# A change to a kernel

A Trainium2 kernel in raw Bass. Each change is traced through the code before it is run; then its result is given, and at the end why.

## The inputs

From the reference program:

~~~python
D_MODEL = 1024
BATCH = 1
SEQ = 256
DEPTH = 1
EPS = 1e-6
GRID_W = 64
D_MIX = D_MODEL
GLA_HEADS = 4
GLA_DK = 64
GLA_DV = 128
GLA_KEY_WIDTH = GLA_HEADS * GLA_DK
GLA_WIDTH = GLA_HEADS * GLA_DV
GLA_GATE_RANK = 16
GLA_GATE_NORM = 16.0
GLA_CHUNK = 64
ATT_HEADS = 8
ATT_KV_HEADS = 2
ATT_HEAD_DIM = 64
ATT_WIDTH = ATT_HEADS * ATT_HEAD_DIM
ATT_KV_WIDTH = ATT_KV_HEADS * ATT_HEAD_DIM
Q_BLOCK = 128
ROPE_THETA = 10000.0
N_GROUPS = 8
EXPERTS_PER_GROUP = 8
N_EXPERTS = N_GROUPS * EXPERTS_PER_GROUP
TOP_K = 2
D_EXPERT = 512
MOE_BLOCK = 128
IN_SIZES = (GLA_KEY_WIDTH, GLA_KEY_WIDTH, GLA_WIDTH, GLA_WIDTH,
            GLA_GATE_RANK, GLA_GATE_RANK,
            ATT_WIDTH, ATT_KV_WIDTH, ATT_KV_WIDTH)
D_IN = 2336
N_MEM = 256
NORM_EPS = 1e-6
NEG_INF = -1e30
MIX_WIDTH = D_MODEL
MOBA_WIDTH = MIX_WIDTH // 2
RET_WIDTH = MIX_WIDTH - MOBA_WIDTH
MOBA_HEAD_DIM = 64
MOBA_HEADS = MOBA_WIDTH // MOBA_HEAD_DIM
MOBA_BLOCK = 256
MOBA_TOPK = 3
MOBA_Q_BLOCK = 32
def setup_inputs(seed=0):
    out = dict(first_inputs(seed))
    for name, value in second_inputs(seed + 1).items():
        if name != "x":
            out[name + "_2"] = value
    return out
def setup_inputs(seed=0):
    import zlib
    import numpy as np
    out = dict(_drawn_inputs(seed))
    spreads = {}
    factors = {'gla_up_fwd_bias': 2.936,
     'gla_out_gain': 3.78,
     'q_norm_gain': 2.859,
     'k_norm_gain': 2.768,
     'b_group': 4.863,
     'b_expert': 5.897,
     'att_out_gain': 4.025,
     'norm2_gain': 2.816}
    for name, (base, spread) in spreads.items():
        noise = np.random.default_rng([zlib.crc32(name.encode()), seed]).standard_normal(out[name].shape)
        drawn = base * np.exp(spread * noise) if base else spread * noise
        out[name] = __import__('jax').numpy.asarray(drawn.astype(out[name].dtype))
    for name, factor in factors.items():
        out[name] = (out[name] * factor).astype(out[name].dtype)
    return out
~~~

## The kernel

This version passes the check below. Parts that the changes do not touch are left out, as marked.

~~~python
from contextlib import ExitStack
import numpy as np
import concourse.bass as bass
from concourse import mybir
F32 = mybir.dt.float32
I32 = mybir.dt.int32
ALU = mybir.AluOpType
ACT = mybir.ActivationFunctionType
AX = mybir.AxisListType
P = 128
SEQ, D = 256, 1024
TT = SEQ // P
KD = D // P
EPS = 1e-6
GLA_H, GLA_DK, GLA_DV, GLA_CHUNK, GLA_RANK = 4, 64, 128, 64, 16
GATE_NORM = 16.0
GQA_H, GQA_KV, HD = 8, 2, 64
NG, EPG, NE, F_EXP = 8, 8, 64, 512
# ... lines 19 to 24 left out
POST_SLOTS = (2, 3, 4, 5, 0)
# ... lines 26 to 37 left out
RING, SLOT = 6, 4096
TOK = 32
BATCH = 4
NB = NE // BATCH
MAX_ROUNDS = SEQ // TOK
# ... lines 43 to 46 left out
PRE_UNITS = 8
FAR = 4096.0
GQA_PAIRS = [(0, 2), (1, 3), (4, 6), (5, 7)]
MOE_UNITS = [(part, q) for q in range(BATCH) for part in ("gate", "up", "down")]
assert len(MOE_UNITS) == 2 * RING
def shape_constants():
# ... lines 53 to 56 left out
    half = GLA_CHUNK // 2
# ... lines 58 to 61 left out
    cols = {
# ... lines 63 to 68 left out
        "rounds": np.tile(TOK * np.arange(1, MAX_ROUNDS), (P, 1)),
# ... lines 70 to 83 left out
    at, n = {}, 0
    for name, a in cols.items():
        at[name] = (n, n + a.shape[1])
# ... lines 87 to 110 left out
def build(nc, t_in, consts, out):
    c1_at, c2_at = consts["c1_at"], consts["c2_at"]
    with ExitStack() as ctx:
# ... lines 114 to 152 left out
        def S(name):
            name = counted.get(name, (name,))[0]
            if name not in sems:
                sems[name] = ctx.enter_context(nc.semaphore(name))
            return sems[name]
        def at(name, value):
            _, base, stride = counted.get(name, (name, 0, 1))
            return S(name), base + stride * value
# ... lines 161 to 167 left out
        big = sb("big", 6144)
# ... lines 169 to 175 left out
        stat = sb("stat", 128)
# ... lines 177 to 183 left out
        ident = C1("ident")
        bank = [ctx.enter_context(nc.psum_tensor(f"bank{i}", [P, 512], F32)) for i in range(8)]
# ... lines 186 to 190 left out
        proj = big[:, 0:TT * D_IN].rearrange("p (t c) -> p t c", t=TT)
# ... lines 192 to 205 left out
        small = big[:, TT * D_IN:6144]
# ... lines 207 to 219 left out
        negmax = stat[:, 64:80]
        esum = stat[:, 80:96]
        ersum = stat[:, 96:112]
        cut_at = [0]
        def cut(n):
            cut_at[0] += n
            return big[:, cut_at[0] - n:cut_at[0]]
        w_route = aux[:, 6144:6144 + KD * 72].rearrange("p (k e) -> p k e", k=KD)
        b_route = aux[:, 6720:6792]
        y_batch = cut(D)
        temps_at = [0]
        def temp(n):
            temps_at[0] += n
            return y_batch[:, temps_at[0] - n:temps_at[0]]
        logits = temp(2 * 72).rearrange("p (t e) -> p t e", t=TT)
        rt = [temp(128).rearrange("p (t e) -> p t e", t=TT) for _ in range(3)]
        r8 = [temp(16).rearrange("p (t e) -> p t e", t=TT) for _ in range(6)]
        rg = [temp(16).rearrange("p (t e) -> p t e", t=TT) for _ in range(4)]
        rs = [temp(TT) for _ in range(12)]
        picked = cut(2 * NE).rearrange("p (t e) -> p t e", t=TT)
        gate_of = cut(2 * NE).rearrange("p (t e) -> p t e", t=TT)
        place = cut(TT * (NE + BATCH)).rearrange("p (t e) -> p t e", t=TT)
# ... lines 242 to 252 stand in the diff
        proj2 = big[:, :].rearrange("p (t c) -> p t c", t=TT)
        xn_flat = xn[:, :, :].rearrange("p t d -> p (t d)")
        c_kT = aux[:, 4096:6144].rearrange("p (k s) -> p k s", k=KD)
        c_v = aux[:, 0:2048].rearrange("p (t d) -> p t d", t=TT)
        mem = row_gain
        cv_weights = [aux[:, k * D:(k + 1) * D] for k in range(4)] + [xT_[:, 0:D], xT_[:, D:2 * D], mix_[:, 0:D], mix_[:, D:2 * D]]
        CV_COLS = CK_COLS = D // NB
# ... lines 260 to 266 left out
        in2_scale = stat[:, 112:114]
# ... lines 268 to 285 left out
        c_qT = big[:, 0:2048].rearrange("p (k s) -> p k s", k=KD)
        ffT = big[:, 0:KF * SEQ].rearrange("p (k s) -> p k s", k=KF)
# ... lines 288 to 290 left out
        down_V, down_Q, down_R = row_gain[:, 1, 0:512], row_gain[:, 1, 512:1024], big[:, 5632:6144]
# ... lines 292 to 295 left out
        P4_PARTS = [(DOWN_BANK["P4"], slice(0, 256)), (bank[7], slice(256, 512))]
        LAST_PARTS = [slice(512, 1024), slice(0, 256), slice(256, 512)]
# ... lines 298 to 308 left out
        for u, c in enumerate(IN2_UNITS):
# ... lines 310 to 322 left out
        for n, kn in enumerate(DOWN_UNITS):
# ... lines 324 to 339 left out
        def down_parts(n):
# ... lines 341 to 343 left out
            rows = [down_S[n][:, P * h * i:P * h * (i + 1)].rearrange("p (k s) -> p k s", k=h) for i in range(4)]
            act_rows = [[ffT[:, 4 * n + h * j:4 * n + h * (j + 1), t * P:(t + 1) * P] for j in range(2)] for t in range(TT)]
            return w, sums, rows, act_rows
# ... lines 347 to 356 left out
        def _(sp):
            for t in range(TT):
                sp.dma_start(x[:, t, :], x_rows[:, t, :]).then_inc(S(f"x_in{t}"), 16)
            for g, (c, n) in enumerate(IN_UNITS):
                src = chunks(t_in["w_in"][0])[:, :, c:c + n]
                dst = slot(g)[:, 0:KD * n].rearrange("p (k c) -> p k c", k=KD)
                if g == 0:
                    sp.dma_start(dst[:, 0:4, :], src[:, 0:4, :]).then_inc(S("w1_first"), 16)
                    sp.dma_start(dst[:, 4:8, :], src[:, 4:8, :]).then_inc(S("w1_in0"), 16)
                else:
                    sp.dma_start(dst, src).then_inc(S(f"w1_in{g}"), 16)
# ... lines 368 to 372 left out
            def moe_load(u, expert):
                part, _ = MOE_UNITS[u]
                w = t_in["w_" + part][0, expert].rearrange("e (p k) c -> p (e k c)", p=P)
                sp.dma_start(slot(PRE_UNITS + u), w).then_inc(S(f"moe_in{u % RING}"), 16)
            def last_load(expert):
                w = t_in["w_down"][0, expert].rearrange("e (p k) c -> p (e k c)", p=P)
                dst, h = slot(PRE_UNITS + 2 * RING - 1), SLOT // 2
                sp.dma_start(dst[:, 0:h], w[:, 0:h]).then_inc(S(f"moe_in{RING - 1}"), 16)
                sp.dma_start(dst[:, h:], w[:, h:]).then_inc(S("moe_half"), 16)
            def moe_slot_free(u, done):
                part, q = MOE_UNITS[u - RING]
                n = done + q + 1 if u >= RING else done - BATCH + q + 1
                sp.wait_ge(*at({"gate": "moe_g", "up": "moe_gu", "down": "moe_d"}[part], n))
            def experts_of(b, u):
                return bass.ds(b * BATCH + MOE_UNITS[u][1], 1)
            rows = chunks(t_in["w_ckv_2"][0])
            def resident(dst, k, n, c, signal):
                sp.dma_start(dst.rearrange("p (k c) -> p k c", k=n), rows[:, k:k + n, c:c + D]).then_inc(S(signal), 16)
# ... lines 391 to 429 left out
            rounds = sp.value_load(rounds_i[0:1, 0:1], min_val=1, max_val=MAX_ROUNDS)
# ... lines 431 to 438 left out
            for u, (src, view, signal, value) in enumerate(post):
                if u < POST_RING:
                    part, q = MOE_UNITS[RING + (POST_SLOTS[u] - G2) % RING]
                    sp.wait_ge(S("moe_d" if part == "down" else "moe_gu"), rounds * NE + (q + 2 - BATCH))
                else:
                    sp.wait_ge(*at(post[u - POST_RING][2], post[u - POST_RING][3]))
                dst = view(post_slot(u))
                if isinstance(src, tuple):
                    for w in range(2):
                        sp.dma_start(dst[:, :, w, :], src[w]).then_inc(S(f"w2_in{u % POST_RING}"), 16)
                else:
                    h = src.shape[1] // 2
                    sp.dma_start(dst[:, 0:h, :], src[:, 0:h, :]).then_inc(S(f"w2_in{u % POST_RING}"), 16)
                    sp.dma_start(dst[:, h:, :], src[:, h:, :]).then_inc(S(f"w2_in{u % POST_RING}"), 16)
# ... lines 453 to 457 left out
        def _(pool):
            def load(dst, src, name):
                pool.dma_start(dst, src).then_inc(S(name), 16)
# ... lines 461 to 474 left out
            def rstd(name, n, width, col, ready):
                pool.wait_ge(*at(f"{name}_ss", ready))
                pool.tensor_scalar(stat[:, col:col + n], stat[:, col:col + n], 1.0 / width, EPS, ALU.mult,
                                   ALU.add).then_inc(S("pool_chain"), 1)
# ... lines 479 to 513 left out
            pool.tensor_tensor(r8[4], r8[1], rs[5].unsqueeze(2).to_broadcast([P, TT, EPG]), ALU.mult).then_inc(S("pool_chain"), 1)
            pool_chain[0] += 1
            pool.wait_ge(*at("pool_chain", pool_chain[0]))
            pool.tensor_tensor(gate_of.rearrange("p t (g e) -> p t g e", g=NG), rg[2].unsqueeze(3).to_broadcast([P, TT, NG, EPG]),
                               r8[4].unsqueeze(2).to_broadcast([P, TT, NG, EPG]), ALU.mult).then_inc(S("gates"), 1)
# ... lines 519 to 542 left out
            pool.tensor_tensor(stat[:, 117:118], stat[:, 114:115], stat[:, 115:116], ALU.add).then_inc(S("pool_chain"), 1)
            pool.wait_ge(*at("pool_chain", pool_chain[0] + 1))
            pool.tensor_scalar(stat[:, 117:118], stat[:, 117:118], 1.0, EPS, ALU.mult, ALU.add).then_inc(S("pool_chain"), 1)
            pool.wait_ge(*at("pool_chain", pool_chain[0] + 2))
            pool.wait_ge(*at("last_ss", 3))
            pool.tensor_tensor(stat[:, 116:117], stat[:, 116:117], stat[:, 117:118], ALU.add).then_inc(S("pool_chain"), 1)
            pool.wait_ge(*at("pool_chain", pool_chain[0] + 3))
            pool.tensor_tensor(stat[:, 57:58], stat[:, 116:117], C1("neghalf", 0, 1), ALU.pow).then_inc(S("of_rstd"), 1)
        @block.tensor
        def _(pe):
# ... lines 553 to 596 left out
            def cross_attention(lag):
# ... lines 598 to 607 left out
                def turn(n):
# ... lines 609 to 655 left out
            for t in range(TT):
                pe.wait_ge(*at(f"x_in{t}", 16))
                transposes("n1", x, t, 4 + 2 * t)
                if t == 0:
                    pe.wait_ge(*at("firstgain_in", 16))
                    pe.transpose(bank[3][:, 0:KD], gain_rows[0:KD, :], ident[0:KD, 0:KD]).then_inc(S("colgain_tp"), 1)
# ... lines 662 to 668 left out
            pe.transpose(bank[7][:, 0:7 * KD], gain_rows, ident[0:7 * KD, 0:7 * KD]).then_inc(S("colgain_tp"), 1)
# ... lines 670 to 860 left out
            pe.matmul(bank[3][:, 0:NE], C1("ones"), picked[:, 0, :], start=True, stop=False).then_inc(S("place_mm"), 1)
            pe.matmul(bank[7][:, 0:NE], C1("ones"), picked[:, 0, :], start=True, stop=False)
            keep_clock(8, 4)
            pe.wait_ge(*at("picked", 2))
            pe.matmul(bank[3][:, 0:NE], C1("before"), picked[:, 1, :], start=False, stop=True).then_inc(S("place_mm"), 1)
# ... lines 866 to 871 stand in the diff
                    for t in range(TT):
                        i = pe.matmul(bank[2 + half][:, (k % 4) * P:(k % 4 + 1) * P], xn[:, t, k * P:(k + 1) * P],
                                      sel[:, t, :], start=(t == 0), stop=(t == TT - 1))
                i.then_inc(S("moe_xg_mm"), 1)
            for half in range(2):
                gather(0, half)
            pe.wait_ge(*at("rounds_ready", 1))
            rounds = pe.value_load(rounds_i[0:1, 0:1], min_val=1, max_val=MAX_ROUNDS)
            with pe.Fori(0, rounds) as c, pe.Fori(0, NB) as b:
                it = c * NB + b
                def arrive(part, q):
                    u = MOE_UNITS.index((part, q))
                    pe.wait_ge(*at(f"moe_in{u % RING}", it * 32 + 16 * (u // RING + 1)))
                def hidden(part, q, dst, signal):
                    arrive(part, q)
                    w = slot(PRE_UNITS + MOE_UNITS.index((part, q))).rearrange("p (k c) -> p k c", k=KD)
                    for k in range(KD):
                        if (part, q, k) == ("gate", 0, 4):
                            pe.wait_ge(*at("moe_xg_v", it + 1))
                        for j in range(4):
                            i = pe.matmul(dst[TOK * j:TOK * (j + 1), 0:P], xg[:, k, TOK * q:TOK * (q + 1)],
                                          w[:, k, j * P:(j + 1) * P], start=(k == 0), stop=(k == KD - 1),
                                          tile_position=(0, TOK * j))
                    i.then_inc(S(signal), 1)
                def memory_rows(q):
                    t, keys = q % 2, q // 2
                    weights, n, c = (ck_weights, CK_COLS, P + t * CK_COLS) if keys else (cv_weights, CV_COLS, t * CV_COLS)
                    if q == 0:
                        pe.wait_ge(*at("cvw_in", 48))
                        pe.wait_ge(*at("moe_v_ev", it + 1))
# ... lines 902 to 906 left out
                def down(q):
                    arrive("down", q)
                    w = slot(PRE_UNITS + MOE_UNITS.index(("down", q))).rearrange("p (k c) -> p k c", k=4)
                    pe.wait_ge(*at("moe_hT", it * BATCH + q + 1))
                    if q >= 2:
                        pe.wait_ge(*at("moe_y_a", it * (2 * BATCH) + 2 * q - 2))
                        pe.wait_ge(*at("moe_y_v", it * (2 * BATCH) + 2 * q - 2))
                    for k in range(4):
                        if (q, k) == (BATCH - 1, 2):
                            pe.wait_ge(*at("moe_half", it * 16 + 16))
                        for m in range(4):
                            i = pe.matmul(bank[6 + q % 2][TOK * m:TOK * (m + 1), 0:SEQ],
# ... lines 919 to 956 stand in the diff
                post_wait(pe, g)
                linear(name, T, lhsT, u, unit_of(g))
            def out_linear(name, T, g, next_T):
                for t in range(TT):
                    wait_T(T, t)
                    for u in range(2):
                        if t == 0:
                            post_wait(pe, g + u)
# ... lines 965 to 971 stand in the diff
                    post_wait(pe, u)
                    w = unit_of(u)
                    for t in range(TT):
                        if u == 0:
                            wait_T("pm", t)
# ... lines 977 to 989 left out
            pe.wait_ge(S("moe_v_ev"), rounds * NB + 1)
            for part, steps in enumerate((11, 11)):
                if part == 1:
                    pe.wait_ge(*at("ck_ev", 2))
                for half in range(2):
                    for j in range(2):
                        for t in range(TT):
                            i = pe.transpose(bank[6 + half][:, j * SEQ + t * P:j * SEQ + (t + 1) * P],
                                             moe_k[:, t, (4 * part + 2 * half + j) * P:(4 * part + 2 * half + j + 1) * P], ident)
# ... lines 999 to 1001 left out
            for w, c0 in enumerate((C_MQ, C_MK)):
                for r in range(4):
                    for t in range(TT):
                        i = pe.transpose(bank[2 + 2 * w + r // 2][:, (r % 2) * SEQ + t * P:(r % 2) * SEQ + (t + 1) * P],
                                         proj2[:, t, c0 + r * P:c0 + (r + 1) * P], ident)
# ... lines 1007 to 1022 left out
            def moba_turn(n):
# ... lines 1024 to 1026 left out
                for c in range(4):
                    i = pe.transpose(bank[4][:, c * P:(c + 1) * P], m_probs[:, n % 2, c * P:(c + 1) * P], ident)
# ... lines 1029 to 1046 left out
            def mix2_transposes(t):
                pe.wait_ge(*at("mix2_n", t + 1))
                for k in range(4):
                    i = pe.transpose(bank[4 + 2 * t + k // 2][:, (k % 2) * P:(k % 2 + 1) * P], mix[:, t, 512 + k * P:512 + (k + 1) * P], ident)
# ... lines 1051 to 1070 left out
            for n in range(8):
# ... lines 1072 to 1079 left out
                if n == 5:
                    pe.wait_ge(*at("rope", 2))
                    for w, c0 in enumerate((C_RQ, C_RK)):
# ... lines 1083 to 1103 left out
            for t in range(TT):
                pe.wait_ge(*at(f"in2_ev{t}", 6))
                pe.wait_ge(*at("moba_o", t + 1))
                for u in range(2):
# ... lines 1108 to 1111 left out
                    product("out2", xT, u, t, unit_of(6 + u), third=(lambda: transposes("pc", xn, 0)) if (t, u) == (1, 1) else None,
                            rows=mix2_rows)
# ... lines 1114 to 1212 left out
            for part in range(2):
                down_product(4, "P4", part, part + 1)
                down_product(5, "P4", part, part + 1).then_inc(S("down_fin"), 1)
        @block.scalar
        def _(act):
# ... lines 1218 to 1230 left out
            def evac_T(name, gain=None, dst=xT, tiles=range(TT), b0=(4, 6)):
                for t in tiles:
# ... lines 1233 to 1236 left out
                    else:
                        for k in range(4):
                            i = A(dst[:, k, t * P:(t + 1) * P], src[:, k * P:(k + 1) * P], ACT.Copy,
# ... lines 1240 to 1244 left out
            for r, name in enumerate(("g_pre_mix_2", "g_mem_2", "g_pre_cross_2", "g_pre_ffn_2",
# ... lines 1246 to 1253 left out
            def in_evac(u):
                c, n = IN_UNITS[u]
                act.wait_ge(*at("in_mm", 2 * u + 1))
                A(proj[:, 0, c:c + n], bank[0][:, 0:n], ACT.Copy, scale=stat[:, 0:1]).then_inc(S("in_ev0"), 1)
# ... lines 1258 to 1287 left out
            A(gqT[:, :, :].rearrange("p r s -> p (r s)"), bank[5][:, :], ACT.Copy, scale=GLA_DK ** -0.5
              ).then_inc(S("gqkT"), 1)
            act.wait_ge(*at("gqa_tp", 1))
            for r in range(2):
                A(gqa_qT[:, 2 * r:2 * r + 2, :].rearrange("p r s -> p (r s)"), bank[2 + r][:, :], ACT.Copy,
                  scale=HD ** -0.5).then_inc(S("gqa_T"), 1)
            def gqa_exp(n):
# ... lines 1295 to 1297 left out
                for j, h in enumerate(GQA_PAIRS[n % 4]):
# ... lines 1299 to 1302 left out
            def gla_copies(t):
                act.wait_ge(*at("gla_o", t + 1))
                for odd in range(2):
                    src = bank[6 + odd][:, 0:2 * P].rearrange("p (r d) -> p r d", r=2)
                    for dst, f, name in ((o_gla[:, t, :], ACT.Copy, "gla_oc"), (gate_tmp[:, 1, t, :], ACT.Square, "gla_sq")):
                        A(dst.rearrange("p (r o d) -> p r o d", r=2, o=2)[:, :, odd, :], src, f).then_inc(S(name), 1)
# ... lines 1309 to 1329 left out
            for t in range(TT):
# ... lines 1331 to 1334 left out
                A(xn[:, t, :].rearrange("p (k q) -> p q k", k=KD), x[:, t, :].rearrange("p (q k) -> p q k", k=KD), ACT.Copy,
                  scale=stat[:, 4 + t:5 + t]).then_inc(S("n2_n"), 1)
# ... lines 1337 to 1341 left out
            def gathered(it):
                act.wait_ge(*at("moe_xg_mm", it * 2 + 1))
                for k in range(4):
                    i = A(xg[:, k, :], bank[2][:, k * P:(k + 1) * P], ACT.Copy, scale=moe_gain[:, k:k + 1])
                i.then_inc(S("moe_xg_a"), 1)
            gathered(0)
            act.wait_ge(*at("rounds_ready", 1))
            rounds = act.value_load(rounds_i[0:1, 0:1], min_val=1, max_val=MAX_ROUNDS)
# ... lines 1350 to 1356 stand in the diff
                    homes = [(home, kept.rearrange("p (t c) -> p t c", t=TT)) for home, kept in homes]
                    if q == 2:
                        act.wait_ge(*at("cvw_in", 48))
                        act.wait_ge(*at("ckw_in", 96))
                        for home, kept in homes:
                            A(kept, home, ACT.Copy)
                    act.wait_ge(*at("moe_g", it * BATCH + q + 1))
                    A(eg[:, q % 2, :], bank[q % 2][:, 0:P], ACT.Silu).then_inc(S("moe_e"), 1)
                    if q == BATCH - 1:
# ... lines 1366 to 1372 stand in the diff
                        for home, kept in homes:
# ... lines 1374 to 1380 stand in the diff
                for u in range(n):
                    act.wait_ge(*at(f"{name}_mm", 2 * u + 1))
                    A(dst_of(u), bank_of(u), ACT.Copy, scale=scale).then_inc(S(f"{name}_ev0"), 1)
            def two_chunks(dst, j):
                return dst[:, 2 * j:2 * j + 2, :].rearrange("p k s -> p (k s)")
            squares("pm", x, 38, mix, lambda t: act.wait_ge(*at("x_final", t + 1)))
            def in2_evac(u):
# ... lines 1388 to 1390 left out
                A(proj2[:, 0, IN2_UNITS[u]:IN2_UNITS[u] + 512], bank[0][:, :], ACT.Copy, scale=in2_scale[:, 0:1]).then_inc(S("in2_ev0"), 1)
            def moba_exp(n):
# ... lines 1393 to 1395 left out
                for j, h in enumerate(heads):
# ... lines 1397 to 1401 left out
            for n in range(4):
                act.wait_ge(*at("k_tp", 1 + n // 2))
                A(c_kT[:, 2 * n:2 * n + 2, :].rearrange("p k s -> p (k s)"), bank[6 + n % 2][:, :], ACT.Copy
                  ).then_inc(S("ck_ev"), 1)
            in2_evac(1)
            for r in range(2):
                act.wait_ge(*at("m_tp", r + 1))
                A(two_chunks(m_qT, r), bank[2 + r][:, :], ACT.Copy, scale=HD ** -0.5).then_inc(S("m_T"), 1)
# ... lines 1410 to 1417 left out
            A(two_chunks(r_qT, 0), bank[6][:, :], ACT.Copy).then_inc(S("r_T"), 1)
            in2_evac(5)
            for t in range(TT):
                act.wait_ge(*at("ret_o", t + 1))
                A(r_square[:, t, :], bank[6 + t][:, :], ACT.Square).then_inc(S("ret_sq"), 1)
                A(ret_o[:, t, :], bank[6 + t][:, :], ACT.Copy).then_inc(S("ret_oc"), 1)
# ... lines 1424 to 1427 left out
            for t in range(TT):
                gate(t)
                act.wait_ge(*at("mix2_tp", t + 1))
                A(xT[:, 4:6, t * P:(t + 1) * P], bank[4 + 2 * t][:, 0:2 * P].rearrange("p (k s) -> p k s", k=2), ACT.Copy
                  ).then_inc(S("mix2_Ta"), 1)
            def y_half(name, t):
                for u in range(2):
                    act.wait_ge(*at(f"{name}_mm", 2 * u + t + 1 if name == "down" else 2 * t + u + 1))
                    A(y[:, t, 512 * u:512 * (u + 1)], bank_y(name, u, t)[:, :], ACT.Copy).then_inc(S(f"{name}_ev{t}"), 1)
# ... lines 1437 to 1450 left out
            def cross_evac(t):
                act.wait_ge(*at("cross_pv", CROSS_H * t + 2))
                A(xT[:, 0:4, t * P:(t + 1) * P], cross_bank(t, 0)[:, :].rearrange("p (k s) -> p k s", k=4), ACT.Copy
# ... lines 1454 to 1471 left out
            def gate_up_turned(i):
                j = 2 * (GU_FIRST + i)
                act.wait_ge(*at("gs_tp", i + 1))
                A(ffT[:, j:j + 2, :].rearrange("p k s -> p (k s)"), bank[7][:, :], ACT.Copy).then_inc(S("ff_h"), 2)
            act.wait_ge(*at("ff_h", 4))
            for i in range(GU_SEVEN):
# ... lines 1478 to 1481 left out
                A(p1, gate_up_bank(i, 0), ACT.Copy).then_inc(S("gs_act"), 1)
# ... lines 1483 to 1487 left out
                A(p7, gate_up_bank(i, 2), ACT.Copy).then_inc(S("gs_act"), 1)
# ... lines 1489 to 1491 left out
                A(p5, gate_up_bank(i, 3), ACT.Copy).then_inc(S("gs_act"), 1)
# ... lines 1493 to 1495 left out
            A(down_p1, DOWN_BANK["P1"][:, :], ACT.Copy).then_inc(S("down_p1"), 1)
            y_square("down", "of", 56, 0)
            for n, c in enumerate(LAST_PARTS):
                act.wait_ge(*at("down_ev1", n + 1))
                A(xn[:, 1, c], y[:, 1, c], ACT.Square, scale=D ** -0.5, accum_out=stat[:, 114 + n:115 + n]).then_inc(S("last_ss"), 1)
        @block.vector
        def _(dve):
# ... lines 1503 to 1594 left out
            def gla_states(di):
                dve.wait_ge(*at("gla_kv", di + 1))
                for n in range(3):
                    ch = n if di == 0 else 3 - n
                    for i4 in (2 * di, 2 * di + 1):
                        if n == 0:
                            i = V.tensor_copy(state[:, i4, 0, :], kv_of(i4, ch))
                        else:
                            i = V.scalar_tensor_tensor(state[:, i4, n, :], state[:, i4, n - 1, :],
                                                       chunk_decay[:, i4, ch:ch + 1], kv_of(i4, ch),
                                                       ALU.mult, ALU.add)
# ... lines 1606 to 1619 left out
            def gqa_output(t):
                dve.wait_ge(*at("gqa_pv", 4 * (t + 1)))
                link(V.reciprocal(ersum[:, 8 * t:8 * t + 8], esum[:, 8 * t:8 * t + 8]))
                V.tensor_tensor(o_att[:, t, :].rearrange("p (h d) -> p h d", d=HD),
                                bank[5][:, :].rearrange("p (h d) -> p h d", d=HD),
                                ersum[:, 8 * t:8 * t + 8].unsqueeze(2).to_broadcast([P, 8, HD]), ALU.mult
                                ).then_inc(S("att_o"), 1)
            def gla_squares_sum(t):
                dve.wait_ge(*at("gla_sq", 2 * (t + 1)))
                V.tensor_reduce(stat[:, 8 + 4 * t:12 + 4 * t], gate_tmp[:, 1, t, :].rearrange("p (h d) -> p h d", h=GLA_H),
                                AX.X, ALU.add).then_inc(S("gla_ss"), 1)
            def gla_norm(t):
                dve.wait_ge(*at("gla_rstd", t + 1))
                og = o_gla[:, t, :].rearrange("p (h d) -> p h d", h=GLA_H)
                link(V.tensor_tensor(og, og, stat[:, 8 + 4 * t:12 + 4 * t].unsqueeze(2).to_broadcast([P, GLA_H, GLA_DV]), ALU.mult))
                link(V.tensor_tensor(og, og, gla_gain.unsqueeze(1).to_broadcast([P, GLA_H, GLA_DV]), ALU.mult))
            def mix_tile(t):
                dve.wait_ge(*at("att_rstd", t + 1))
                V.scalar_tensor_tensor(mix[:, t, 512:1024], o_att[:, t, :], stat[:, 2 + t:3 + t], att_gain, ALU.mult, ALU.mult)
# ... lines 1639 to 1688 left out
            def add_out(name, t, u):
                xs = x[:, t, 512 * u:512 * (u + 1)]
                dve.wait_ge(*at(f"{name}_mm", 2 * t + u + 1))
                V.tensor_tensor(xs, xs, bank[(2 * u + t) % 4][:, :], ALU.add).then_inc(S(f"{name}_ev{t}"), 1)
            add_out("out", 0, 0)
            add_out("out", 0, 1)
            add_out("out", 1, 0)
# ... lines 1696 to 1702 stand in the diff
            V.memset(stat[:, 124:125], 0.0).then_inc(S("moe_v_ev"), 1)
            V.memset(stat[:, 126:127], 0.0).then_inc(S("moe_half"), 16 * (NB - 1))
            V.memset(first_round, 1.0)
            V.tensor_copy(slots_now, C1("slot"))
            lg, le = logits[:, :, 0:NG], logits[:, :, NG:]
            def over(v, n):
                return v.unsqueeze(2).to_broadcast([P, TT, n])
            def pick(t):
                dve.wait_ge(*at("route_mm", t + 1))
                dve.wait_ge(*at("n2_rstd", t + 1))
                link(V.scalar_tensor_tensor(logits[:, t, :], bank[t][:, 0:72], stat[:, 4 + t:5 + t], b_route, ALU.mult, ALU.add))
# ... lines 1714 to 1718 left out
                link(V.scalar_tensor_tensor(own_group, ranked.unsqueeze(2).to_broadcast([P, NG, EPG]), most,
                                            le[:, t, :].rearrange("p (g e) -> p g e", g=NG), ALU.is_equal, ALU.mult))
                V.tensor_scalar(group, ranked, most, None, ALU.is_equal)
                link(V.tensor_reduce(r8[0][:, t, :], own_group.rearrange("p g e -> p e g"), AX.X, ALU.add))
                above, below = (rt[n][:, t, :].rearrange("p (i j) -> p i j", i=EPG) for n in (1, 2))
                other = r8[0][:, t, :].unsqueeze(1).to_broadcast([P, EPG, EPG])
                own = r8[0][:, t, :].unsqueeze(2).to_broadcast([P, EPG, EPG])
# ... lines 1726 to 1728 left out
                link(V.tensor_reduce(r8[3][:, t, :], above, AX.X, ALU.add))
                V.scalar_tensor_tensor(picked[:, t, :].rearrange("p (g e) -> p g e", g=NG),
                                       r8[3][:, t, :].unsqueeze(1).to_broadcast([P, NG, EPG]), 1.5,
                                       group.unsqueeze(2).to_broadcast([P, NG, EPG]), ALU.is_lt, ALU.mult).then_inc(S("picked"), 1)
# ... lines 1733 to 1735 left out
            link(V.tensor_scalar(rt[0], picked, FAR, -FAR, ALU.mult, ALU.add))
            V.tensor_tensor(rg[0], lg, over(rs[0], NG), ALU.subtract).then_inc(S("route_d"), 1)
            for t in range(TT):
                dve.wait_ge(*at("place_mm", t + 1))
                i = V.tensor_tensor(place[:, t, 0:NE], bank[2 + t][:, 0:NE], rt[0][:, t, :], ALU.add)
            link(i)
            def select(b):
                for t in range(TT):
                    i = V.tensor_tensor(sel[:, t, :].rearrange("p (q j) -> p q j", q=BATCH),
                                        slots_now.unsqueeze(1).to_broadcast([P, BATCH, TOK]),
                                        place[:, t, b].unsqueeze(2).to_broadcast([P, BATCH, TOK]), ALU.is_equal)
                i.then_inc(S("moe_sel"), 1)
            select(slice(0, BATCH))
            V.tensor_scalar(place[:, :, NE:], place[:, :, 0:BATCH], -float(TOK), None, ALU.add)
# ... lines 1750 to 1754 left out
            link(V.tensor_scalar(rounds_f[0:1, 0:7], C1("rounds")[0:1, :], rs[2][0:1, 0:1], 1.0, ALU.is_lt, ALU.add,
# ... lines 1756 to 1758 left out
            V.tensor_reduce(rs[3], rg[1], AX.X, ALU.add)
            dve.wait_ge(*at("route_e", 2))
            link(V.tensor_tensor(r8[1], r8[4], r8[5], ALU.mult))
            link(V.tensor_reduce(rs[4], r8[1], AX.X, ALU.add))
# ... lines 1763 to 1765 left out
            rounds = dve.value_load(rounds_i[0:1, 0:1], min_val=1, max_val=MAX_ROUNDS)
            def gathered(it):
                dve.wait_ge(*at("moe_xg_mm", it * 2 + 2))
                V.tensor_tensor(xg[:, 4:8, :], bank[3][:, :].rearrange("p (k s) -> p k s", k=4),
                                moe_gain[:, 4:8].unsqueeze(2).to_broadcast([P, 4, P]), ALU.mult).then_inc(S("moe_xg_v"), 1)
            gathered(0)
            dve.wait_ge(*at("gates", 1))
# ... lines 1773 to 1778 stand in the diff
                            sel_gate[:, t, :].rearrange("p (q j) -> p q j", q=BATCH),
                            sel[:, t, :].rearrange("p (q j) -> p q j", q=BATCH),
                            gate_of[:, t, bass.ds(b * BATCH, BATCH)].unsqueeze(2).to_broadcast([P, BATCH, TOK]),
                            ALU.mult)
                    i.then_inc(S("moe_selg"), 1)
                    dve.wait_ge(*at("moe_xg_mm", it * 2 + 2))
                    dve.wait_ge(*at("moe_selg", it + 1))
                    select(bass.ds(b * BATCH + BATCH, BATCH))
                    for q in range(BATCH):
                        dve.wait_ge(*at("moe_e", it * BATCH + q + 1))
                        dve.wait_ge(*at("moe_gu", it * BATCH + q + 1))
                        V.tensor_tensor(hx[:, q % 2, :, :].rearrange("p j f -> p f j"),
                                        eg[:, q % 2, :].rearrange("p (f j) -> p f j", j=4),
                                        bank[5][:, 0:P].rearrange("p (f j) -> p f j", j=4),
                                        ALU.mult).then_inc(S("moe_h"), 1)
                        dve.wait_ge(*at("moe_h", it * BATCH + q + 1))
                        V.transpose(hT[:, q % 2, :], hx[:, q % 2, :, :].rearrange("p j f -> p (j f)")
# ... lines 1796 to 1817 stand in the diff
                for u in range(n):
                    dve.wait_ge(*at(f"{name}_mm", 2 * u + 2))
                    if scale is None:
                        i = V.tensor_copy(dst_of(u), bank_of(u))
                    else:
                        i = V.tensor_scalar(dst_of(u), bank_of(u), scale, None, ALU.mult)
                    i.then_inc(S(f"{name}_ev1"), 1)
            def two_chunks(dst, j):
                return dst[:, 2 * j:2 * j + 2, :].rearrange("p k s -> p (k s)")
# ... lines 1827 to 1835 left out
            def rope(c0, nh, hw, name):
                v = proj2[:, :, c0:c0 + nh * HD].rearrange("p t (h d) -> p t h d", d=HD)
                lo, hi = v[:, :, :, 0:hw], v[:, :, :, hw:2 * hw]
                cos, sin = (C2(f"{name}_{f}").rearrange("p (t d) -> p t d", t=TT).unsqueeze(2)
                            .to_broadcast([P, TT, nh, hw]) for f in ("cos", "sin"))
                tmp = [rope_tmp[:, n, :, 0:nh * hw].rearrange("p t (h d) -> p t h d", d=hw) for n in range(4)]
                for n, (a, b) in enumerate(((lo, cos), (hi, sin), (hi, cos), (lo, sin))):
# ... lines 1843 to 1845 left out
                V.tensor_tensor(hi, tmp[2], tmp[3], ALU.add).then_inc(S("rope"), 1)
            def moba_max(n):
# ... lines 1848 to 1853 left out
                link(V.tensor_tensor(p, bank[2 + n % 2][:, :].rearrange("p (j s) -> p j s", s=w),
                                     C2("causal", 2 * P - w, 2 * P).unsqueeze(1).to_broadcast([P, len(heads), w]), ALU.add))
                V.tensor_reduce(negmax[:, c:c + 2 * len(heads) - 1:2], p, AX.X, ALU.max, negate=True
                                ).then_inc(S("moba_nm"), 1)
            def moba_scale(n):
                t, heads = MOBA_GROUPS[n]
                w, c = (t + 1) * P, MOBA_H * t + heads[0]
                c = slice(c, c + 2 * len(heads) - 1, 2)
                dve.wait_ge(*at("moba_exp", n + 1))
                link(V.reciprocal(ersum[:, c], esum[:, c]))
                for j, h in enumerate(heads):
# ... lines 1865 to 1925 left out
            for t in range(TT):
                dve.wait_ge(*at("ret_sq", t + 1))
                V.tensor_reduce(stat[:, 40 + RET_H * t:40 + RET_H * (t + 1)],
                                r_square[:, t, :].rearrange("p (h d) -> p h d", h=RET_H), AX.X, ALU.add).then_inc(S("ret_ss"), 1)
# ... lines 1930 to 1950 left out
            def add_normed(of, col, signal, t, parts=1):
                dve.wait_ge(*at(f"{of}_rstd", t + 1))
                for n in range(parts):
                    c = slice(n * D // parts, (n + 1) * D // parts)
                    V.scalar_tensor_tensor(x[:, t, c], y_gained[:, c], stat[:, col + t:col + t + 1], x[:, t, c],
                                           ALU.mult, ALU.add).then_inc(S(signal), 1)
# ... lines 1957 to 2045 left out
            for i in range(GU_SEVEN):
# ... lines 2047 to 2074 left out
                V.tensor_tensor(c12, p1, gate_up_bank(i, 3), ALU.add).then_inc(S("gs_dve"), 1)
# ... lines 2076 to 2129 left out
~~~

## The check

Each version is built for the chip and then run in the instruction-level simulator with its race detector on. The run must end, and the outputs must be finite and agree with the reference within bounds. A version can fail by a data race, a semaphore race, a deadlock, NaN or inf, wrong values, a read of memory that it has not written, or a refusal by the build. The simulator fills memory that was never written with NaN and refuses most reads of bytes that still belong to an earlier tile. The race detector takes semaphore waits and drains, with what follows from them, as order. Queue order serves between TensorE's matmuls and transposes, except in the row-tile case below; on another engine it does not order a compute instruction's write after an earlier compute instruction's read, whatever the distance. It also counts as data races, when nothing orders them, two engines on one PSUM bank and 32-partition quadrant, reads included; two matmuls from different row tiles of one tiling mode into one bank and quadrant; and two Pool instructions in which different Q7 cores both read or both write the same 16 partitions, the cores being counted from each operand's start partition. A wait on an engine's compute instruction covers its earlier compute instructions. Most reads of SBUF or PSUM bytes last written under another tensor's name are refused, padding included.

## Change 1, to the kernel above

~~~diff
--- before.py
+++ after.py
@@ -242,11 +242,14 @@
         slots_now = cut(TOK)
         rounds_f = cut(8)
         sel = cut(2 * P).rearrange("p (t s) -> p t s", t=TT)
-        sel_gate = cut(2 * P).rearrange("p (t s) -> p t s", t=TT)
-        sel_gateT = cut(2 * P)
+        sel_T = cut(4 * P)
+        sel_gate = sel_T[:, 0:2 * P].rearrange("p (t s) -> p t s", t=TT)
+        sel_lastT = sel_T[:, 0:2 * P]
+        sel_gateT = sel_T[:, 2 * P:4 * P]
         xg = cut(KD * P).rearrange("p (k s) -> p k s", k=KD)
         eg = cut(2 * P).rearrange("p (i c) -> p i c", i=2)
         hx = cut(2 * P).rearrange("p (i j f) -> p i j f", i=2, j=4)
+        y_last = big[:, cut_at[0] - 3 * P:cut_at[0] - P]
         hT = cut(2 * P).rearrange("p (i c) -> p i c", i=2)
         ck_rows = big[:, cut_at[0]:cut_at[0] + 2 * D]
         assert cut_at[0] + 2 * D <= 6144
@@ -866,6 +869,7 @@
             pe.matmul(bank[7][:, 0:NE], C1("ones"), picked[:, 1, :], start=False, stop=True).then_inc(S("total_mm"), 1)
             keep_clock(2, 4)
             pe.wait_ge(*at("n2_n", TT))
+            sel_rep = sel_gate[:, :, 3 * TOK:4 * TOK].unsqueeze(2).to_broadcast([P, TT, BATCH, TOK])
             def gather(it, half):
                 pe.wait_ge(*at("moe_sel", it + 1))
                 for k in range(4 * half, 4 * half + 4):
@@ -919,38 +923,58 @@
                                           hT[:, q % 2, TOK * k:TOK * (k + 1)], w[:, k, SEQ * m:SEQ * (m + 1)],
                                           start=(k == 0), stop=(k == 3), tile_position=(0, TOK * m))
                     i.then_inc(S("moe_d"), 1)
+                def combine_three(n, dst):
+                    t, half = n // 2, n % 2
+                    pe.matmul(dst[:, :], sel_gateT[0:3 * TOK, t * P:(t + 1) * P],
+                              y_batch[0:3 * TOK, half * 512:(half + 1) * 512], start=True, stop=True
+                              ).then_inc(S("moe_cmb"), 1)
                 pe.wait_ge(*at("moe_xg_a", it + 1))
                 for q in range(BATCH):
                     if q < 2:
-                        pe.wait_ge(*at("moe_xadd", it * 4 + 1 + q))
+                        pe.wait_ge(*at("moe_xadd", it * 8 + 5 + q))
                     hidden("gate", q, bank[q % 2], "moe_g")
                     if q == 0:
                         pe.wait_ge(*at("moe_selg", it + 1))
                         for t in range(TT):
-                            i = pe.transpose(bank[5][:, t * P:(t + 1) * P], sel_gate[:, t, :], ident)
+                            pe.transpose(bank[5][:, SEQ + t * P:SEQ + (t + 1) * P], sel_gate[:, t, :], ident)
+                            i = pe.transpose(bank[5][:, t * P:(t + 1) * P], sel_rep[:, t, :], ident)
                         i.then_inc(S("moe_selT_tp"), 1)
                         pe.wait_ge(*at("moe_selT", it + 1))
                     if q == 2:
                         memory_rows(2)
+                    if q == 1:
+                        pe.wait_ge(*at("moe_xadd", it * 8 + 8))
+                        gather(it + 1, 0)
                     if q == 3:
-                        pe.wait_ge(*at("moe_xadd", it * 4 + 4))
-                        gather(it + 1, 0)
+                        pe.wait_ge(*at("moe_y_a", it * (2 * BATCH) + 2 * q))
+                        pe.wait_ge(*at("moe_y_v", it * (2 * BATCH) + 2 * q))
+                        combine_three(0, bank[0])
+                        combine_three(1, bank[6])
                     hidden("up", q, bank[5], "moe_gu")
                     if q < 2:
                         memory_rows(q)
                     if q == 2:
                         memory_rows(3)
+                        gather(it + 1, 1)
                     if q == 3:
-                        gather(it + 1, 1)
+                        pe.wait_ge(*at("moe_xadd", it * 8 + 9))
+                        combine_three(2, bank[0])
+                        pe.wait_ge(*at("moe_xadd", it * 8 + 10))
+                        combine_three(3, bank[6])
                     down(q)
-                for n in range(4):
-                    t, half = n // 2, n % 2
-                    if n < 2:
-                        pe.wait_ge(*at("moe_y_a", it * (2 * BATCH) + 2 * BATCH - 1 + half))
-                        pe.wait_ge(*at("moe_y_v", it * (2 * BATCH) + 2 * BATCH - 1 + half))
-                    pe.matmul(bank[n][:, :], sel_gateT[:, t * P:(t + 1) * P],
-                              y_batch[:, half * 512:(half + 1) * 512], start=True, stop=True
-                              ).then_inc(S("moe_cmb"), 1)
+                pe.wait_ge(*at("moe_y_a", it * (2 * BATCH) + 2 * BATCH))
+                pe.wait_ge(*at("moe_y_v", it * (2 * BATCH) + 2 * BATCH))
+                pe.wait_ge(*at("moe_xadd", it * 8 + 11))
+                pe.wait_ge(*at("moe_xg_a", it + 2))
+                pe.wait_ge(*at("moe_xg_v", it + 2))
+                for turn in range(2):
+                    for n, m in enumerate((0, 2, 1, 3) if turn == 0 else (1, 3, 0, 2)):
+                        rows = slice(TOK * m, TOK * (m + 1))
+                        i = pe.matmul(bank[n][:, SEQ * (m % 2):SEQ * (m % 2 + 1)],
+                                      sel_lastT[rows, (n // 2) * P:(n // 2 + 1) * P], y_last[rows, :],
+                                      start=True, stop=True, tile_position=(TOK * m, 0))
+                        if turn == 1:
+                            i.then_inc(S("moe_cmb"), 1)
             def unit_of(g):
                 return post_slot(g).rearrange("p (k c) -> p k c", k=KD)
             def post_linear(name, T, lhsT, u, g):
@@ -965,7 +989,7 @@
                         product(name, xT, u, t, unit_of(g + u),
                                 third=(lambda: transposes(next_T, xn, 0)) if (t, u) == (1, 1) else None)
             for t in range(TT):
-                pe.wait_ge(S("moe_xadd"), rounds * (4 * NB) + 2 + 2 * t)
+                pe.wait_ge(S("moe_xadd"), rounds * (8 * NB) + 6 + 2 * t)
                 transposes("pm", x, t, 4 + 2 * t)
             def in2_products():
                 for u in range(6):
@@ -1350,7 +1374,7 @@
             with act.Fori(0, rounds) as c, act.Fori(0, NB) as b:
                 it = c * NB + b
                 act.wait_ge(*at("moe_selT_tp", it + 1))
-                A(sel_gateT, bank[5][:, 0:SEQ], ACT.Copy).then_inc(S("moe_selT"), 1)
+                A(sel_T, bank[5][:, 0:2 * SEQ], ACT.Copy).then_inc(S("moe_selT"), 1)
                 for q in range(BATCH):
                     rows_at = bass.ds(b * CV_COLS, CV_COLS)
                     homes = [(moe_v[:, :, rows_at], kept_v), (moe_k[:, :, rows_at], kept_k)]
@@ -1366,7 +1390,9 @@
                         act.wait_ge(*at("moe_gu", it * BATCH + BATCH))
                         gathered(it + 1)
                     act.wait_ge(*at("moe_d", it * BATCH + q + 1))
-                    for m in (0, 2):
+                    if q == BATCH - 1:
+                        A(y_last[:, 0:P], bank[7][:, 0:P], ACT.Copy).then_inc(S("moe_y_a"), 2)
+                    for m in (0, 2) if q < BATCH - 1 else ():
                         A(y_batch[TOK * q:TOK * (q + 1), SEQ * m:SEQ * (m + 1)],
                           bank[6 + q % 2][TOK * m:TOK * (m + 1), 0:SEQ], ACT.Copy).then_inc(S("moe_y_a"), 1)
                     if q == BATCH - 1:
@@ -1374,7 +1400,7 @@
                             i = A(home, kept, ACT.Copy)
                         i.then_inc(S("moe_v_ev"), 1)
             for t in range(TT):
-                act.wait_ge(S("moe_xadd"), rounds * (4 * NB) + 2 + 2 * t)
+                act.wait_ge(S("moe_xadd"), rounds * (8 * NB) + 6 + 2 * t)
                 square("fin", x, 6, mix, t)
                 evac_T("pm", 1, tiles=(t,))
             def evac_even(name, n, dst_of, bank_of, scale=1.0):
@@ -1696,7 +1722,7 @@
             evac_T("n2", 5, tiles=(0,), b0=(4, 4))
             add_out("out", 1, 1)
             evac_T("n2", 5, tiles=(1,), b0=(4, 4))
-            V.memset(stat[:, 120:121], 0.0).then_inc(S("moe_xadd"), 4)
+            V.memset(stat[:, 120:121], 0.0).then_inc(S("moe_xadd"), 8)
             V.memset(stat[:, 122:123], 0.0).then_inc(S("moe_g"), 1)
             V.memset(stat[:, 125:126], 0.0).then_inc(S("moe_gu"), 1)
             V.memset(stat[:, 123:124], 0.0).then_inc(S("moe_d"), 1)
@@ -1773,6 +1799,12 @@
             with dve.Fori(0, rounds) as c:
                 with dve.Fori(0, NB) as b:
                     it = c * NB + b
+                    def add_part(n, part, k=0):
+                        xs = x[:, n // 2, (n % 2) * 512:(n % 2 + 1) * 512]
+                        dve.wait_ge(*at("moe_cmb", it * 8 + k + n + 1))
+                        if k:
+                            dve.wait_ge(*at("moe_xadd", it * 8 + 8 + n + 1))
+                        V.tensor_tensor(xs, xs, part[:, :], ALU.add).then_inc(S("moe_xadd"), 1)
                     dve.wait_ge(*at("moe_sel", it + 1))
                     for t in range(TT):
                         i = V.tensor_tensor(
@@ -1796,22 +1828,25 @@
                                     ).then_inc(S("moe_hT"), 1)
                         if q == BATCH - 1:
                             gathered(it + 1)
+                            add_part(2, bank[0])
+                            add_part(3, bank[6])
                         dve.wait_ge(*at("moe_d", it * BATCH + q + 1))
-                        for m in (1, 3):
+                        if q == BATCH - 1:
+                            V.tensor_copy(y_last[:, P:2 * P], bank[7][:, P:2 * P]).then_inc(S("moe_y_v"), 2)
+                        for m in (1, 3) if q < BATCH - 1 else ():
                             V.tensor_copy(y_batch[TOK * q:TOK * (q + 1), SEQ * m:SEQ * (m + 1)],
                                           bank[6 + q % 2][TOK * m:TOK * (m + 1), 0:SEQ]).then_inc(S("moe_y_v"), 1)
                         if q == 2:
                             for n, kept in enumerate((kept_v, kept_k)):
                                 V.copy_predicated(kept, first_round.bitcast(I32), bank[4][:, n * P:(n + 1) * P])
+                            add_part(0, bank[0])
+                            add_part(1, bank[6])
                     for n in range(4):
-                        t, half = n // 2, n % 2
-                        xs = x[:, t, half * 512:(half + 1) * 512]
-                        dve.wait_ge(*at("moe_cmb", it * 4 + n + 1))
-                        V.tensor_tensor(xs, xs, bank[n][:, :], ALU.add).then_inc(S("moe_xadd"), 1)
+                        add_part(n, bank[n], 4)
                 V.memset(first_round, 0.0)
                 V.tensor_scalar(slots_now, slots_now, float(TOK), None, ALU.add).then_inc(S("moe_round"), 1)
                 dve.wait_ge(*at("moe_round", c + 1))
-            dve.wait_ge(*at("moe_xadd", rounds * (4 * NB) + 4))
+            dve.wait_ge(*at("moe_xadd", rounds * (8 * NB) + 8))
             V.memset(stat[:, 121:122], 0.0).then_inc(S("moe_x"), 1)
             dve.wait_ge(*at("finalgain_in", 16))
             def evac_odd(name, n, dst_of, bank_of, scale=None):
~~~

### Trace

1. The diff, in order.
- Buffers: `sel_T = cut(4 * P)` replaces two cuts of 2P. `sel_gate` and `sel_lastT` share columns 0:256, and `sel_gateT` is 256:512. `y_last` is a 256-column view laid over the end of `eg` and the start of `hx`.
- PE setup: `sel_rep`, a broadcast view of the fourth expert's 32 columns of `sel_gate`.
- PE loop: `combine_three` (K = 96, banks 0 and 6), four transposes into bank 5, moved gathers, and a final combine of eight row-tiled matmuls into banks 0 to 3. Semaphores are `moe_xadd` and `moe_cmb` at 8 per trip, and `moe_y_a`/`moe_y_v`.
- PE and ACT after the loop: `moe_xadd` thresholds at `rounds * (8 * NB)`.
- ACT loop: copies 512 columns of bank 5 to `sel_T`. At q = 3 one copy `bank[7][:, 0:P]` to `y_last[:, 0:P]`, increment 2.
- DVE: seed 8 on `moe_xadd`, `add_part`, and at q = 3 one copy `bank[7][:, P:2 * P]` to `y_last[:, P:2 * P]`, increment 2.

2. Buffer sharing of `sel_T`. DVE writes `sel_gate` and PE transposes it after `moe_selg`. The last transpose raises `moe_selT_tp`, and only then does ACT overwrite all 512 columns. Does the next trip's DVE write of `sel_gate` meet PE reads of `sel_lastT`? DVE ends the trip with `moe_cmb` at it*8+8, raised by the last row-tiled matmul, and PE had passed `moe_selT` earlier. Closed. Column meaning also agrees: bank 5 columns 0:256 hold the `sel_rep` transposes and 256:512 the `sel_gate` ones, matching `sel_lastT` and `sel_gateT`. Four 128-column outputs of fp32 fill exactly one 2 KiB bank.

3. `sel_rep[:, t, :]` is [128, 4, 32] with a step of 0 on the middle dim. Dim 0 still steps one partition, and later dims are element steps, which the Trainium skill's SBUF page allows an operand. Whether the builder's shape check takes a 3-D operand for a 128 by 128 transpose is not printed, so a small doubt about refusal stays.

4. `y_last`. When it is defined, `cut_at[0]` is the end of `hx` (256 columns). The slice end-384 to end-128 is therefore `eg[:, 1, :]` followed by `hx[:, 0]`. At q = 3, `eg[:, 1]` is read by the DVE product that raises `moe_h`. The transpose follows, then `moe_hT`, then `down(3)`, then `moe_d`, on which ACT waits before writing. `hx[:, 0]` was last read by the transpose of q = 2, which `moe_hT` and the later `moe_d` cover. On the next trip, `hx[:, 0]` is written after DVE's `moe_cmb` wait, and `eg[:, 1]` after a later `moe_g`. The SBUF overlap closes.

5. Counts. The seed is 8. In trip 0, the q = 2 adds bring `moe_xadd` to 9 and 10, the q = 3 adds to 11 and 12, and the final ones to 13 through 16. PE's `it * 8 + 5 + q` gives 5 and 6 in trip 0 (met by the seed) and 13 and 14 in trip 1, the final adds of banks 0 and 1. That fits `hidden("gate", q, bank[q % 2])`. `it * 8 + 8` before `gather(it + 1, 0)` gives 16 in trip 1, so banks 2 and 3 are free. For a middle trip, it = 5, the same lines give 45, 46 and 48, where trip 4 ends at 48. After the loop, `rounds * 128 + 8` is the final total with NB = 16. Closed.

6. Is there a cycle? At q = 3 PE needs `moe_y_a` and `moe_y_v` at it*8+6, raised by three evacuations of two each. DVE's `add_part(0)` and `add_part(1)` come after its own copies of q = 2, so they do not precede what PE needs. PE then issues `combine_three(0)` and `(1)`, and after `up` waits on 9 and 10, which those adds raise. `combine_three(2)` and `(3)` come before `down(3)`, and DVE adds them before its wait on `moe_d`. `down(3)` needs `moe_hT`, raised before those adds. The tail waits on `moe_xadd` 11 and on `moe_xg_a`/`moe_xg_v` at it+2, all raised by `gathered(it + 1)` and the adds at q = 3. No cycle appears.

7. Bank reuse by the three-expert part. Bank 0 last held gate q = 2, read by ACT before its evacuation of q = 2. Bank 6 held `down(2)`, read by both evacuations. `moe_y_*` at 6 covers both. The later reuse of banks 0 and 6 waits on `moe_xadd` 9 and 10. Closed.

8. Evacuation of the fourth expert. The old code divided bank `6 + q % 2` by quadrant: ACT took m = 0 and 2 (partitions 0-31 and 64-95), DVE took m = 1 and 3. Those never share a quadrant. The new lines at q = 3 are
`A(y_last[:, 0:P], bank[7][:, 0:P], ACT.Copy)` and
`V.tensor_copy(y_last[:, P:2 * P], bank[7][:, P:2 * P])`.
Each reads all 128 partitions of bank 7, so each touches all four quadrants, and only the columns differ. Does anything order them? ACT waits `moe_gu`, runs `gathered(it + 1)`, waits `moe_d` at it*4+4 and copies. DVE runs `gathered`, two adds, waits the same `moe_d` value and copies. DVE has no wait on `moe_y_a` there, and ACT none on `moe_y_v` or anything raised after DVE's copy. The adds DVE waits for depend on `moe_cmb` from before `down(3)`, which ACT's copy follows, so they cannot order it. Both are released by the same increment. The Trainium skill's PSUM page says that two engines on one bank and quadrant at once collide, disjoint columns and read against read included. This is a data race by the check's rule, met in trip 0 and in every trip after it.

9. The final combine. Turn 0 issues (bank 0, m 0), (bank 1, m 2), (bank 2, m 1), (bank 3, m 3). Turn 1 issues (0, m 1), (1, m 3), (2, m 0), (3, m 2). Values are right: bank n takes D chunks 2*(n%2) and 2*(n%2)+1. Yet bank 0 gets an output on all 128 partitions from row tile 0 and then, three matmuls later, one from row tile 32, with `tile_position=(TOK * m, 0)` and no wait between. Queue order does not serve across row tiles of one tiling mode in one bank and quadrant, as the PSUM page of the Trainium skill also warns. Disjoint halves of the bank do not help. This is a second data race, on banks 0 to 3. `start=True` in turn 1 clears only bits, so the values of turn 0 would stay.

10. Weighing. Semaphore counts, aliasing and the dependency chain hold. Two PSUM conflicts stand. First in each trip is the unordered ACT and DVE read of bank 7. Next is the pair of row tiles per bank in the tail. Neither depends on an omitted line, since both engines' code around the copies is printed. The remaining alternative is a refusal of the 3-D transpose operand at build. The forecast is a data race, found as a PSUM bank conflict in the first trip.

Verdict before the run: it fails with a data race (chance of passing: 4 in 100).

### Result

The version was refused by the build.

~~~text
AssertionError: matmul: the stationary operand (lhsT) lowers to [[6144, 128], [0, 4], [1, 32]], which must be a [K, M] pattern with exactly one free dimension (got 3 dims including the partition dim); slice or rearrange lhsT so its free dims merge (the compiler back end: "RHS AP can only have one free dimension")
  line 2162, in kernel: build(nc, t_in, consts, out)
  line 554, in build: @block.tensor
  line 940, in _: i = pe.transpose(bank[5][:, t * P:(t + 1) * P], sel_rep[:, t, :], ident)
~~~

## Trying a fix

The message rejects line 940, `pe.transpose` of `sel_rep[:, t, :]`. The change's `to_broadcast` gives the stationary operand free dims [0, 4] and [1, 32] beside [6144, 128]. A step of 0 over 32 columns cannot merge with step 1; one free dimension is required. Step 3 only doubted this. Four copies can come from plain 32-column operands. Identity matmuls into partitions `TOK * m` of bank 5 supply them at column tiles, in row tile 0, without new buffers. The build stopped before two faults of steps 8 and 9. ACT and DVE both read every quadrant of bank 7; halves of 64 partitions separate them. Banks 0 to 3 each take two row tiles; giving bank m only row tile m, with both token tiles, cures it. Every final add then touches both token tiles, so readers need +8.

~~~diff
--- before.py
+++ after.py
@@ -870,5 +870,4 @@
             keep_clock(2, 4)
             pe.wait_ge(*at("n2_n", TT))
-            sel_rep = sel_gate[:, :, 3 * TOK:4 * TOK].unsqueeze(2).to_broadcast([P, TT, BATCH, TOK])
             def gather(it, half):
                 pe.wait_ge(*at("moe_sel", it + 1))
@@ -938,5 +937,8 @@
                         for t in range(TT):
                             pe.transpose(bank[5][:, SEQ + t * P:SEQ + (t + 1) * P], sel_gate[:, t, :], ident)
-                            i = pe.transpose(bank[5][:, t * P:(t + 1) * P], sel_rep[:, t, :], ident)
+                            for m in range(4):
+                                i = pe.matmul(bank[5][TOK * m:TOK * (m + 1), t * P:(t + 1) * P],
+                                              sel_gate[:, t, 3 * TOK:4 * TOK], ident,
+                                              start=True, stop=True, tile_position=(0, TOK * m))
                         i.then_inc(S("moe_selT_tp"), 1)
                         pe.wait_ge(*at("moe_selT", it + 1))
@@ -968,11 +970,11 @@
                 pe.wait_ge(*at("moe_xg_a", it + 2))
                 pe.wait_ge(*at("moe_xg_v", it + 2))
-                for turn in range(2):
-                    for n, m in enumerate((0, 2, 1, 3) if turn == 0 else (1, 3, 0, 2)):
+                for t in range(TT):
+                    for m in range(4):
                         rows = slice(TOK * m, TOK * (m + 1))
-                        i = pe.matmul(bank[n][:, SEQ * (m % 2):SEQ * (m % 2 + 1)],
-                                      sel_lastT[rows, (n // 2) * P:(n // 2 + 1) * P], y_last[rows, :],
+                        i = pe.matmul(bank[m][:, SEQ * t:SEQ * (t + 1)],
+                                      sel_lastT[rows, t * P:(t + 1) * P], y_last[rows, :],
                                       start=True, stop=True, tile_position=(TOK * m, 0))
-                        if turn == 1:
+                        if t == TT - 1:
                             i.then_inc(S("moe_cmb"), 1)
             def unit_of(g):
@@ -990,5 +992,5 @@
                                 third=(lambda: transposes(next_T, xn, 0)) if (t, u) == (1, 1) else None)
             for t in range(TT):
-                pe.wait_ge(S("moe_xadd"), rounds * (8 * NB) + 6 + 2 * t)
+                pe.wait_ge(S("moe_xadd"), rounds * (8 * NB) + 8)
                 transposes("pm", x, t, 4 + 2 * t)
             def in2_products():
@@ -1392,5 +1394,5 @@
                     act.wait_ge(*at("moe_d", it * BATCH + q + 1))
                     if q == BATCH - 1:
-                        A(y_last[:, 0:P], bank[7][:, 0:P], ACT.Copy).then_inc(S("moe_y_a"), 2)
+                        A(y_last[0:2 * TOK, :], bank[7][0:2 * TOK, 0:SEQ], ACT.Copy).then_inc(S("moe_y_a"), 2)
                     for m in (0, 2) if q < BATCH - 1 else ():
                         A(y_batch[TOK * q:TOK * (q + 1), SEQ * m:SEQ * (m + 1)],
@@ -1401,5 +1403,5 @@
                         i.then_inc(S("moe_v_ev"), 1)
             for t in range(TT):
-                act.wait_ge(S("moe_xadd"), rounds * (8 * NB) + 6 + 2 * t)
+                act.wait_ge(S("moe_xadd"), rounds * (8 * NB) + 8)
                 square("fin", x, 6, mix, t)
                 evac_T("pm", 1, tiles=(t,))
@@ -1800,9 +1802,7 @@
                 with dve.Fori(0, NB) as b:
                     it = c * NB + b
-                    def add_part(n, part, k=0):
+                    def add_part(n, part):
                         xs = x[:, n // 2, (n % 2) * 512:(n % 2 + 1) * 512]
-                        dve.wait_ge(*at("moe_cmb", it * 8 + k + n + 1))
-                        if k:
-                            dve.wait_ge(*at("moe_xadd", it * 8 + 8 + n + 1))
+                        dve.wait_ge(*at("moe_cmb", it * 8 + n + 1))
                         V.tensor_tensor(xs, xs, part[:, :], ALU.add).then_inc(S("moe_xadd"), 1)
                     dve.wait_ge(*at("moe_sel", it + 1))
@@ -1833,5 +1833,5 @@
                         dve.wait_ge(*at("moe_d", it * BATCH + q + 1))
                         if q == BATCH - 1:
-                            V.tensor_copy(y_last[:, P:2 * P], bank[7][:, P:2 * P]).then_inc(S("moe_y_v"), 2)
+                            V.tensor_copy(y_last[2 * TOK:4 * TOK, :], bank[7][2 * TOK:4 * TOK, 0:SEQ]).then_inc(S("moe_y_v"), 2)
                         for m in (1, 3) if q < BATCH - 1 else ():
                             V.tensor_copy(y_batch[TOK * q:TOK * (q + 1), SEQ * m:SEQ * (m + 1)],
@@ -1843,5 +1843,9 @@
                             add_part(1, bank[6])
                     for n in range(4):
-                        add_part(n, bank[n], 4)
+                        xs = x[:, :, SEQ * n:SEQ * (n + 1)]
+                        dve.wait_ge(*at("moe_cmb", it * 8 + 4 + n + 1))
+                        dve.wait_ge(*at("moe_xadd", it * 8 + 12))
+                        V.tensor_tensor(xs, xs, bank[n][:, :].rearrange("p (t c) -> p t c", t=TT),
+                                        ALU.add).then_inc(S("moe_xadd"), 1)
                 V.memset(first_round, 0.0)
                 V.tensor_scalar(slots_now, slots_now, float(TOK), None, ALU.add).then_inc(S("moe_round"), 1)
~~~

Each stationary operand now has one free dimension, and the eight small matmuls fill columns 0:256 of bank 5 in the layout `sel_lastT` expects. Bank 7 is split by quadrant, and each tail bank sees one row tile. Totals stay at 8 per trip; the wait on `it * 8 + 12` orders each trip's final adds to `x` after that trip's earlier adds. Left-out declarations, such as `counted`, and the builder's treatment of 32-row tiles remain the risk. A pass is likely, without certainty. Chance of passing: 75 in 100.

The patched version passed the check.

The pass confirms that the build takes the 32-column operands and that the whole patch satisfies the check; it was not run on a chip. It cures the refused operand. The small matmuls are one way to make the four copies, not the only one: the build's rule asks only that each stationary operand have one free dimension. The bank 7 split and one row tile per tail bank were not tested alone, so neither they nor the faults they target are proven by a run. Given up: tile 0's readers after the loop now wait for all four final adds.

## Why change 1 failed

The message supplies the deciding rule: a stationary operand is [K, M] with exactly one free dimension. In `pe.transpose` the data is that operand, since the Trainium skill's TensorE page gives `out = in.T @ identity` and a matmul as `lhsT.T @ rhs`. Before the change the transpose took `sel_gate[:, t, :]`, a plain slice with one free dim, which kept these lines legal.

On a chip. The build refuses this version, so no program exists and nothing reaches a chip.

The trace in hindsight. Step 3 went wrong. It had the right operand, "[128, 4, 32] with a step of 0 on the middle dim", but tested it with the SBUF page's rule that later dims are element steps. That rule is about where later dims lead, not about how many of them a stationary operand may have, so it could not settle the question, and the step left "a small doubt". The printed `to_broadcast` and the argument order of `pe.transpose` show two unmergeable free dims on the stationary side. Step 10 then ranked a refusal below two races, although a refusal precedes any run.

Steps 8 and 9 name faults that no run tested. The printed lines support both under the check's rules, but the refusal came first, and the patched version changes both places together with the operand, so its pass does not show that either fault would have been reported. Step 9 also miscounts: bank 0's second matmul is the fourth after the first, with three between.

To carry over. When a view becomes the data of a PE transpose or the lhsT of a matmul, write out its lowered [step, count] pairs and check that the free dims merge into one; a step of 0 with a count above 1 before a unit-step run of several elements does not. Settle such an operand before ranking any race.
